# A change to a kernel

A Trainium2 kernel in raw Bass. Each change is traced through the code before it is run; then its result is given, and at the end why.

## The inputs

From the reference program:

~~~python
D_MODEL = 1024
BATCH = 1
SEQ = 512
DEPTH = 2
N_META = 16
D_FF = 2816
NORM_EPS = 1e-6
NEG_INF = -1e30
SWA_Q_HEADS = 8
SWA_KV_HEADS = 2
SWA_HEAD_DIM = 64
SWA_WINDOW = 128
SWA_BLOCK = 128
REL_BUCKETS = 32
REL_MAX_DIST = 128
SWA_Q_DIM = SWA_Q_HEADS * SWA_HEAD_DIM
SWA_KV_DIM = SWA_KV_HEADS * SWA_HEAD_DIM
DN_HEADS = 4
DN_HEAD_DIM = 128
DN_DIM = DN_HEADS * DN_HEAD_DIM
DN_CONV = 4
DN_CHUNK = 64
GLA_HEADS = 4
GLA_KEY_DIM = D_MODEL // 2
GLA_VAL_DIM = D_MODEL
GLA_GATE_RANK = 16
GLA_GATE_NORM = 16.0
GLA_CHUNK = 64
N_EVEN = (DEPTH + 1) // 2
N_ODD = DEPTH // 2
EVEN_IN_SIZES = (SWA_Q_DIM, SWA_KV_DIM, SWA_KV_DIM, DN_DIM, DN_DIM, DN_DIM, DN_DIM, DN_HEADS, DN_HEADS)
EVEN_IN_DIM = sum(EVEN_IN_SIZES)
EVEN_MIX_DIM = SWA_Q_DIM + DN_DIM
ODD_IN_SIZES = (GLA_KEY_DIM, GLA_KEY_DIM, GLA_VAL_DIM, GLA_VAL_DIM, GLA_GATE_RANK)
ODD_IN_DIM = sum(ODD_IN_SIZES)
kernel_name = "hybrid_swa_deltanet_gla_macaron"
_drawn_inputs = setup_inputs
def setup_inputs(seed: int = 0) -> dict:
    key = jax.random.key(seed)
    ks = jax.random.split(key, 24)
    f32 = jnp.float32
    def nrm(k, shape, fan_in):
        return jax.random.normal(k, shape, f32) * fan_in ** -0.5
    dt = jnp.exp(jax.random.uniform(ks[10], (N_EVEN, DN_HEADS), f32) * (math.log(0.1) - math.log(0.001))
                 + math.log(0.001))
    return {
        "x": jax.random.normal(ks[0], (BATCH, SEQ, D_MODEL), f32),
        "meta_tokens": jax.random.normal(ks[1], (N_META, D_MODEL), f32),
        "norm_w": 1.0 + 0.02 * jax.random.normal(ks[2], (DEPTH, 6, D_MODEL), f32),
        "ffn_w_gate": nrm(ks[3], (DEPTH, 2, D_MODEL, D_FF), D_MODEL),
        "ffn_w_up": nrm(ks[4], (DEPTH, 2, D_MODEL, D_FF), D_MODEL),
        "ffn_w_down": nrm(ks[5], (DEPTH, 2, D_FF, D_MODEL), D_FF),
        "rel_bias_table": 0.5 * jax.random.normal(ks[6], (REL_BUCKETS, SWA_Q_HEADS), f32),
        "even_w_in": nrm(ks[7], (N_EVEN, D_MODEL, EVEN_IN_DIM), D_MODEL),
        "even_conv_w": nrm(ks[8], (N_EVEN, DN_CONV, 3 * DN_DIM), DN_CONV),
        "swa_sinks": jax.random.normal(ks[9], (N_EVEN, SWA_Q_HEADS), f32),
        "dn_a_log": jnp.log(jax.random.uniform(ks[11], (N_EVEN, DN_HEADS), f32, 1.0, 16.0)),
        "dn_dt_bias": dt + jnp.log(-jnp.expm1(-dt)),
        "dn_norm_w": 1.0 + 0.02 * jax.random.normal(ks[12], (N_EVEN, DN_HEAD_DIM), f32),
        "even_w_out": nrm(ks[13], (N_EVEN, EVEN_MIX_DIM, D_MODEL), EVEN_MIX_DIM),
        "odd_w_in": nrm(ks[14], (N_ODD, D_MODEL, ODD_IN_DIM), D_MODEL),
        "gla_w_gate_up": nrm(ks[15], (N_ODD, GLA_GATE_RANK, GLA_KEY_DIM), GLA_GATE_RANK),
        "gla_b_gate": 0.1 * jax.random.normal(ks[16], (N_ODD, GLA_KEY_DIM), f32),
        "gla_norm_w": 1.0 + 0.02 * jax.random.normal(ks[17], (N_ODD, GLA_VAL_DIM // GLA_HEADS), f32),
        "odd_w_out": nrm(ks[18], (N_ODD, GLA_VAL_DIM, D_MODEL), GLA_VAL_DIM),
    }
def setup_inputs(seed=0):
    import zlib
    import numpy as np
    out = dict(_drawn_inputs(seed))
    spreads = {}
    factors = {'swa_sinks': 4.274, 'dn_norm_w': 3.105, 'gla_norm_w': 5.699}
    for name, (base, spread) in spreads.items():
        noise = np.random.default_rng([zlib.crc32(name.encode()), seed]).standard_normal(out[name].shape)
        drawn = base * np.exp(spread * noise) if base else spread * noise
        out[name] = __import__('jax').numpy.asarray(drawn.astype(out[name].dtype))
    for name, factor in factors.items():
        out[name] = (out[name] * factor).astype(out[name].dtype)
    return out
~~~

## The kernel

This version passes the check below. Parts that the changes do not touch are left out, as marked.

~~~python
from contextlib import ExitStack
import numpy as np
import concourse.bass as bass
from concourse import mybir
ACT = mybir.ActivationFunctionType
ALU = mybir.AluOpType
AX = mybir.AxisListType
F32 = mybir.dt.float32
F32R = mybir.dt.float32r
P = 128
META = 16
SEQ = 512
TOK = META + SEQ
D = 1024
DT = D // P
FF = 2816
FT = FF // P
FH = FT // 2
# ... lines 19 to 22 left out
QH, KVH, HD = 8, 2, 64
GRP = QH // KVH
NBLK = SEQ // P
DH = 4
CONV = 4
GH = 4
# ... lines 29 to 34 stand in the diff
RANK = 16
DN_DIM = 128
CONST_LOADS = 11
# ... lines 38 to 40 left out
TAIL = "tail"
# ... lines 42 to 70 left out
        cols = first + np.arange(len(rel))
# ... lines 72 to 85 left out
class Phase:
    def __init__(self, kind, layer, slots, cols, before, ffn=None):
        self.kind, self.layer, self.slots, self.cols, self.ffn = kind, layer, slots, cols, ffn
        self.slot0 = before["slots"]
        self.evac0 = before["evac"]
        self.f0 = before["f"]
        self.x0 = before["x"]
        self.a0 = before["a"]
        before["slots"] += slots
        if kind in ("gu", "in"):
            before["evac"] += slots
        if kind == "gu":
            before["a"] += slots // 2
# ... lines 99 to 112 stand in the diff
def plan(stop=None):
    n = {"slots": 0, "evac": 0, "f": 0, "x": 0, "a": 0}
    steps = []
    norms = 0
    sums = 0
# ... lines 118 to 124 stand in the diff
            n["x"] += DT
    norm(0, None, 0, False, FULL)
    for layer in range(2):
        cols = FULL
        for ffn in range(2):
            if ffn:
                cols = TAIL if layer else FULL
            steps.append(("dense", Phase("gu", layer, 2 * FT, cols, n, ffn=ffn)))
# ... lines 133 to 149 left out
def halves(cols):
    if cols == TAIL:
        return [(META, SEQ)]
    return [(0, HALF), (HALF, HALF)]
def token_cols(tile, cols):
    if cols == TAIL:
        return tile[:, META:TOK]
    return tile.rearrange("p (a b) -> p a b", a=2)
# ... lines 158 to 164 stand in the diff
            step.after = next((s for k, s in steps[at:] if k == "norm"), None)
    return steps
class Core:
    def __init__(self, nc, ctx, steps):
        self.nc, self.steps = nc, steps
        self.phases = [s for kind, s in steps if kind == "dense"]
        last = [s for kind, s in steps if kind == "norm"][-1]
        self.h_total = last.h0 + DT
        def sb(name, shape, dt=F32):
            return ctx.enter_context(nc.sbuf_tensor(name, shape, dt))
        def sem(name):
            return ctx.enter_context(nc.semaphore(name))
        self.h = sb("h", [P, DT, TOK])
        self.w_hl = sb("w_hl", [P, RING, 2, FH * P], F32R)
        self.stage = sb("stage", [P, 2, FH * P])
        self.rinv = sb("rinv", [P, TOK])
        self.sq_sum = sb("sq_sum", [P, TOK])
        self.t_gate = sb("t_gate", [P, TOK])
        self.t_up = sb("t_up", [P, TOK])
        self.ident = sb("ident", [P, P])
        self.ones = sb("ones", [P, P])
        self.norm_cols = sb("norm_cols", [P, 12 * DT])
# ... lines 187 to 192 stand in the diff
        self.acts = sb("acts", [P, 2, FT, TOK], F32R)
        self.psum = ctx.enter_context(nc.psum_tensor("psum", [P, 8, 512], F32))
        self.f_down = self.at("f_down", [P, DT, TOK], self.x_at)
        self.f_mix = self.at("f_mix", [P, DT, TOK], self.arena)
        at = self.arena
        def rows_at(name, rows, width):
            nonlocal at
            buf = self.at(name, [rows, width], at)
# ... lines 201 to 219 left out
        self.f_out = sem("f_out")
        self.sq_made = sem("sq_made")
        self.sq_added = sem("sq_added")
        self.sum_ready = sem("sum_ready")
# ... lines 224 to 229 stand in the diff
        self.consts_in = sem("consts_in")
        self.consts_set = sem("consts_set")
        self.cols_ready = sem("cols_ready")
# ... lines 233 to 236 left out
        self.out_flip = sem("out_flip")
        self.out_left = sem("out_left")
        self.out_right = sem("out_right")
# ... lines 240 to 245 stand in the diff
    def at(self, name, shape, offset, dt=F32):
        return self.nc.alloc_sbuf_tensor_at(name, shape, dt, offset=offset)
    def slot_kind(self, g):
        for p in self.phases:
            if p.slot0 <= g < p.slot0 + p.slots:
                if p.kind == "in" and g == p.slot0 + p.slots - 1:
                    return DT, RANK if p.layer else EVEN_GATES
                return (FH if p.kind == "down" else DT), P
        return None
class Slot:
    def __init__(self, phase, i, u, off=0):
        self.i, self.u, self.off = i, u, off
        self.base = phase.slot0 + u + off
        self.local = i * RING + (u + off)
        self.ring = self.base % RING
        self.stage = self.base % 2
        self.pair = self.ring
        self.peeled = isinstance(i, int)
        self.twice = phase.twice
# ... lines 265 to 270 left out
def walk(core, phase, engine, step, ahead=0):
# ... lines 272 to 286 left out
def split_hi(core, act, slot, kind):
    act.wait_ge(core.w_landed[slot.stage], slot.landed())
    if not slot.peeled or slot.count() > RING:
        act.wait_ge(core.slot_used, slot.count(RING))
    act.activation(weights(core.w_hl[:, slot.ring, 0, :], *kind), weights(core.stage[:, slot.stage, :], *kind),
                   ACT.Copy).then_inc(core.w_hi, 1)
def split_lo(core, dve, slot, kind):
# ... lines 294 to 296 left out
def split_ahead(core, engine, half, phase, i, u):
    slot = Slot(phase, i, u, AHEAD)
    g = phase.slot0 + (i * RING if isinstance(i, int) else RING) + u + AHEAD
    kind = core.slot_kind(g)
    if kind:
        half(core, engine, slot, kind)
# ... lines 303 to 305 left out
    for kind, phase in core.steps:
# ... lines 307 to 313 left out
def load_slot(core, sp, a, phase, i, u):
# ... lines 315 to 321 left out
    elif phase.kind == "down":
        w = a["ffn_w_down"][phase.layer, phase.ffn]
        half = u % 2
# ... lines 325 to 331 left out
    tiles = FH if phase.kind == "down" else DT
# ... lines 333 to 342 left out
    for part, moved in ((0, 0), (0, 1), (1, 0)):
        lhs = core.w_hl[:, slot.ring, part, w_tile * P:(w_tile + 1) * P]
        for b, (t0, n) in enumerate(halves(phase.cols)):
# ... lines 346 to 349 left out
def tensor_dense(core, pe, phase):
# ... lines 351 to 353 left out
    if phase.kind == "down":
        def step(i, u):
# ... lines 356 to 359 left out
            if u % 2 == 0:
                if isinstance(i, int) and i == 0:
                    pe.wait_ge(k.scaled, phase.evac0 - RING + 1 + u)
                else:
                    pe.wait_ge(k.f_out, m + (phase.f0 - 1))
            for kk in range(FH):
                kt = (u % 2) * FH + kk
                if isinstance(i, int) and i == 0 and u < 2:
                    pe.wait_ge(k.act_lo, phase.a0 - FT + kt + 1)
                op = products(k, pe, phase, slot, kt, kk, k.acts, kt == 0, kt == FT - 1)
            op.then_inc(k.slot_used, 1)
        walk(k, phase, pe, step)
        return
    early = phase.kind != "out"
    if early:
        group = [Slot(phase, 0, u) for u in range(RING - 1)]
        for slot in group:
            weights_ready(slot)
            slot.out_pair = slot.pair
        for kt in range(DT):
            pe.wait_ge(k.x_lo, phase.x0 - DT + kt + 1)
            for slot in group:
# ... lines 382 to 387 stand in the diff
    def step(i, u):
        if early and isinstance(i, int) and i == 0 and u < RING - 1:
            return
# ... lines 391 to 397 stand in the diff
                pe.wait_ge(k.scaled, i * RING + (u + phase.evac0 - RING + 1))
        for kt in range(DT):
            op = products(k, pe, phase, slot, kt, kt, k.x_hl, kt == 0, kt == DT - 1)
        op.then_inc(k.slot_used, 1)
    walk(k, phase, pe, step)
def token_sum(core, pe, norm, n):
    pe.wait_ge(core.sq_added, DT * (n + 1))
    for b, (t0, w) in enumerate(halves(norm.cols)):
# ... lines 406 to 411 stand in the diff
    pe.wait_ge(k.consts_in, 16 * CONST_LOADS)
    pe.transpose(k.psum[:, 0, 0:12 * DT], k.rows_norm[0:12 * DT, :], k.ident[0:12 * DT, 0:12 * DT])
    pe.transpose(k.psum[:, 1, 0:VEC_ROWS], k.rows_vec[0:VEC_ROWS, :], k.ident[0:VEC_ROWS, 0:VEC_ROWS])
    pe.matmul(k.psum[0:QH, 2, 0:512], k.table[:], k.bucket_hot[:, 0:512], start=True, stop=True)
    pe.matmul(k.psum[0:QH, 3, 0:V_ALL - 512], k.table[:], k.bucket_hot[:, 512:V_ALL], start=True,
              stop=True).then_inc(k.cols_flip, 1)
    pe.wait_ge(k.tok_in, 32)
    for kt in range(DT):
        pair = (kt + 2) % RING
        if kt >= 2:
            pe.wait_ge(k.h_new, max(kt - RING + 1, 1))
            pe.wait_ge(k.cols_ready, 4)
        pe.transpose(k.psum[:, 2 * pair, 0:META], k.rows_meta[0:META, kt * P:(kt + 1) * P], k.ident[0:META, 0:META])
        for b in range(NBLK):
            at = META + b * P if b < 2 else (b - 2) * P
            op = pe.transpose(k.psum[:, 2 * pair + b // 2, at:at + P], k.rows_x[:, b, kt * P:(kt + 1) * P], k.ident[:])
        op.then_inc(k.tok_flip, 1)
    pe.wait_ge(k.h_new, DT)
    for kind, step in k.steps:
        if kind == "dense":
# ... lines 432 to 439 stand in the diff
            odd_tensor(k, pe, step)
    for b in range(NBLK):
# ... lines 442 to 444 left out
        for kt in range(DT):
# ... lines 446 to 452 left out
def bank_cols(core, pair, cols):
    if cols == TAIL:
        return core.psum[:, 2 * pair, 0:SEQ]
    return core.psum[:, 2 * pair:2 * pair + 2, 0:HALF]
def root(core, act, norm, n, half):
    k = core
    act.wait_ge(k.sum_ready, n + 1)
# ... lines 460 to 469 stand in the diff
        act.wait_ge(k.h_new, norm.h0 + kt + 1)
        tile = k.h[:, kt, norm.t0:TOK]
        col = norm.pre_col + kt
        act.activation(k.x_hl[:, 0, kt, norm.t0:TOK], tile, ACT.Copy,
                       scale=k.norm_cols[:, col:col + 1]).then_inc(k.x_hi, 1)
        if kt >= 2:
# ... lines 476 to 486 stand in the diff
            if u % 2 == 0:
                act.wait_ge(k.scaled, slot.local + (phase.evac0 + 1))
                act.activation(token_cols(k.t_gate[:, :], phase.cols), token_cols(k.t_gate[:, :], phase.cols),
                               ACT.Silu).then_inc(k.gate_silu, 1)
            else:
                act.wait_ge(k.act_full, t + (phase.a0 + 1))
                act.activation(token_cols(tile_at(k.acts[:, 0], t), phase.cols), token_cols(k.t_up[:, :], phase.cols),
                               ACT.Copy).then_inc(k.act_hi, 1)
        elif phase.kind == "down" and u % 2:
            pair = (phase.slot0 + u - 1) % RING
            result_tile(k, act, phase, slot, pair, i * 2 + u // 2, u // 2, k.f_down)
        elif phase.kind == "out":
            result_tile(k, act, phase, slot, slot.pair, slot.local, u % 2, k.f_mix)
    walk(k, phase, act, step, AHEAD)
def tile_at(buf, t):
    if isinstance(t, int):
        return buf[:, t, :]
    return buf[:, bass.ds(t, 1), :].rearrange("p a t -> p (a t)")
def result_tile(core, act, phase, slot, pair, m, odd, buf):
    k, norm = core, phase.after
    src = bank_cols(k, pair, phase.cols)
    act.wait_ge(k.slot_used, slot.count())
    if not (isinstance(m, int) and m < 2):
        act.wait_ge(k.sq_added, m + (DT * norm.post_sum - 1))
    squares = k.t_up if odd else k.t_gate
    act.activation(token_cols(squares[:, :], phase.cols), src, ACT.Square).then_inc(k.sq_made, 1)
    col = norm.post_col + m
    scale = k.norm_cols[:, col:col + 1] if isinstance(m, int) else k.norm_cols[:, bass.ds(col, 1)]
    act.activation(token_cols(tile_at(buf, m), phase.cols), src, ACT.Copy, scale=scale).then_inc(k.f_out, 1)
def scalar_program(core, act):
    k = core
    act.wait_ge(k.cols_flip, 1)
    act.activation(k.norm_cols[:, :], k.psum[:, 0, 0:12 * DT], ACT.Copy).then_inc(k.cols_ready, 1)
    act.activation(k.vec_cols[:, 0:VEC_ROWS], k.psum[:, 1, 0:VEC_ROWS], ACT.Copy).then_inc(k.cols_ready, 1)
    act.activation(k.bias_row[0:QH, 0:512], k.psum[0:QH, 2, 0:512], ACT.Copy).then_inc(k.cols_ready, 1)
    act.activation(k.bias_row[0:QH, 512:V_ALL], k.psum[0:QH, 3, 0:V_ALL - 512], ACT.Copy).then_inc(k.cols_ready, 1)
# ... lines 523 to 526 left out
    for kind, step in k.steps:
# ... lines 528 to 535 left out
    for b in range(NBLK):
        act.wait_ge(k.out_flip, 2 * b + 1)
        act.activation(k.rows_out[:, b, 0:512], k.psum[:, 4 * (b % 2), :], ACT.Copy).then_inc(k.out_left, 1)
def vector_norm(core, dve, norm):
# ... lines 540 to 550 stand in the diff
        dve.scalar_tensor_tensor(k.x_hl[:, 1, kt, t0:TOK], k.h[:, kt, t0:TOK], k.norm_cols[:, col:col + 1],
                                 k.x_hl[:, 0, kt, t0:TOK].bitcast(F32), ALU.mult, ALU.subtract).then_inc(k.x_lo, 1)
    for kt in range(DT):
        if norm.post_sum is not None:
            if kt == 0:
# ... lines 556 to 567 stand in the diff
    k = core
    def step(i, u):
        slot = Slot(phase, i, u)
        src = bank_cols(k, slot.pair, phase.cols)
        rinv = token_cols(k.rinv[:, :], phase.cols)
        if phase.kind not in ("gu", "in"):
# ... lines 574 to 581 stand in the diff
            if slot.peeled and slot.local == phase.slots - 1:
                rows = RANK if phase.layer else EVEN_GATES
            if slot.peeled:
                tile = k.proj[phase.layer][0:rows, slot.local, :]
                src = k.psum[0:rows, 2 * slot.pair:2 * slot.pair + 2, 0:HALF]
                rinv = token_cols(k.rinv[0:rows, :], phase.cols)
            else:
                tile = tile_at(k.proj[phase.layer], slot.local)
            dve.tensor_tensor(token_cols(tile, FULL), src, rinv, ALU.mult).then_inc(k.scaled, 1)
        elif u % 2 == 0:
            dve.tensor_tensor(token_cols(k.t_gate[:, :], phase.cols), src, rinv, ALU.mult).then_inc(k.scaled, 1)
        else:
# ... lines 594 to 597 left out
            dve.tensor_tensor(up, src, rinv, ALU.mult).then_inc(k.scaled, 1)
# ... lines 599 to 609 left out
def vector_program(core, dve):
    k = core
    dve.memset(k.ones[:, :], 1.0).then_inc(k.consts_set, 1)
    dve.memset(k.eps[:, 0:1], EPS).then_inc(k.consts_set, 1)
    dve.memset(k.eps[:, 1:2], 4 * EPS).then_inc(k.consts_set, 1)
    dve.memset(k.eps[:, 2:3], DN_DIM * EPS).then_inc(k.consts_set, 1)
    dve.memset(k.table[BUCKETS:BUCKETS + 1, :], MASKED).then_inc(k.consts_set, 1)
    for kt in range(DT):
        pair = (kt + 2) % RING
        dve.wait_ge(k.tok_flip, kt + 1)
        dve.tensor_copy(k.h[:, kt, 0:META + 2 * P], k.psum[:, 2 * pair, 0:META + 2 * P])
        dve.tensor_copy(k.h[:, kt, META + 2 * P:TOK], k.psum[:, 2 * pair + 1, 0:2 * P]).then_inc(k.h_new, 1)
    for u in range(AHEAD):
        split_lo(k, dve, Slot(k.phases[0], 0, u), (DT, P))
    for kind, step in k.steps:
        if kind == "dense":
            vector_dense(k, dve, step)
        elif kind == "norm":
            vector_norm(k, dve, step)
        elif step.layer == 0:
            even_vector(k, dve, step)
        else:
            odd_vector(k, dve, step)
    for b in range(NBLK):
        dve.wait_ge(k.out_flip, 2 * b + 2)
        dve.tensor_copy(k.rows_out[:, b, 512:D], k.psum[:, 4 * (b % 2) + 1, :]).then_inc(k.out_right, 1)
def add_squares(core, pool, n, cols):
    k = core
    t0 = META if cols == TAIL else 0
    for m in range(DT):
        buf = (k.t_up if m % 2 else k.t_gate)[:, t0:TOK]
        if m == 0:
            if n:
                pool.wait_ge(k.sum_ready, n)
            pool.wait_ge(k.sq_made, DT * n + 1)
            pool.tensor_copy(k.sq_sum[:, t0:TOK], buf).then_inc(k.sq_added, 1)
        else:
# ... lines 647 to 652 stand in the diff
        (k.ident[:, :], a["masks"][:, C_ID:C_ID + P]),
        (k.rows_norm[0:12 * DT, :], a["norm_w"].rearrange("l n (k p) -> (l n k) p", p=P)),
        (k.rows_vec[0:48, :], a["even_conv_w"][0].rearrange("c (k p) -> (c k) p", p=P)),
# ... lines 656 to 662 left out
        (k.heads[:, QH + DH:QH + 2 * DH], a["dn_dt_bias"][0:1, :].broadcast_to([P, DH])),
# ... lines 664 to 666 left out
        pool.dma_start(dst, src).then_inc(k.consts_in, 16)
    pool.wait_ge(k.cols_ready, 4)
    pool.dma_start(a["bias_scratch"], k.bias_row[0:QH, :]).then_inc(k.bias_stored, 16)
    for kind, step in k.steps:
        if kind == "norm":
# ... lines 672 to 677 stand in the diff
        elif kind == "mix":
            odd_gpsimd(k, pool, step, a)
    pool.wait_ge(k.bias_stored, 16)
Q_TILE, K_TILE, V_TILE, DN_TILE, Z_TILE, GATE_TILE = 0, 4, 5, 6, 18, 22
# ... lines 682 to 684 left out
class Even:
    def __init__(self, core):
        at, a, x = core.at, core.arena, core.x_at
# ... lines 688 to 693 left out
        self.bias = at("bias", [P, QH, BANDS], tail)
# ... lines 695 to 742 left out
        self.spread_set = core.sem("e_spread_set")
# ... lines 744 to 792 left out
def even_gpsimd(core, pool, mix, a):
    k, e = core, core.even
    pool.wait_ge(k.slot_used, mix.slots)
# ... lines 796 to 811 left out
def even_tensor(core, pe, mix):
# ... lines 813 to 815 left out
    for c, (t0, n) in enumerate(BLOCKS):
# ... lines 817 to 831 left out
        t0, n = BLOCKS[b]
# ... lines 833 to 843 left out
    for i, (b, kv) in enumerate(UNITS):
        if i + 1 < len(UNITS):
            scores(i + 1)
        t0, n = BLOCKS[b]
# ... lines 848 to 861 left out
        for odd in range(2):
            out = ps[HD * odd:HD * (odd + 1), 7, :].rearrange("p (g q) -> p g q", q=P)[:, 0:2, 0:n]
            for j, w in enumerate(pieces):
                block = 0 if j == 0 else (1 if b == 1 else b - 2 + j)
# ... lines 866 to 870 left out
def even_scalar(core, act, mix):
# ... lines 872 to 874 left out
    act.activation(e.v_rows[0:META, 0, :], ps[0:META, 4, 0:P], ACT.Copy).then_inc(e.v_rows_set, 1)
    act.activation(e.v_rows[:, 1:4, :], ps[:, 4, P:4 * P].rearrange("p (c d) -> p c d", d=P), ACT.Copy)\
        .then_inc(e.v_rows_set, 1)
    act.activation(e.v_rows[:, 4, :], ps[:, 5, 0:P], ACT.Copy).then_inc(e.v_rows_set, 1)
    for t in range(3 * DH):
        conv_first(k, e, act, t, mix)
    for i, (b, kv) in enumerate(UNITS):
# ... lines 882 to 893 left out
        act.activation(spread_cols(e.probs_t[0:META, i % 2, 0, :], n), spread_cols(ps[0:META, 4, :], n),
                       ACT.Copy).then_inc(e.p_copied, 1)
# ... lines 896 to 898 left out
        else:
            act.activation(st[:, 3, 0:1], st[:, 3, 0:1], ACT.Copy).then_inc(e.p_copied, 1)
        act.wait_ge(e.o_made, i + 1)
        t0 = BLOCKS[b][0]
        act.activation(e.o_swa[:, 2 * kv:2 * kv + 2, t0:t0 + n],
                       ps[:, 7, :].rearrange("p (g q) -> p g q", q=P)[:, 0:2, 0:n], ACT.Copy).then_inc(e.o_copied, 1)
# ... lines 905 to 907 left out
def conv_first(k, e, act, t, mix):
# ... lines 909 to 911 left out
    act.activation(e.conv[:, t, :], e.proj[:, DN_TILE + t, :], ACT.Copy,
                   scale=k.vec_cols[:, col:col + 1]).then_inc(e.conv_first, 1)
def conv_taps(k, e, dve, pair):
    for back in range(1, CONV):
        for t in (2 * pair, 2 * pair + 1):
# ... lines 917 to 923 left out
            dve.scalar_tensor_tensor(out, e.proj[:, DN_TILE + t, 0:TOK - back], k.vec_cols[:, col:col + 1], out,
                                     ALU.mult, ALU.add).then_inc(e.conv_tap, 1)
def even_vector(core, dve, mix):
    k, e = core, core.even
    ps = k.psum
    for h in range(QH):
        dve.wait_ge(e.bias_flip, h + 1)
        dve.tensor_copy(e.bias[:, h, :], ps[:, h % 4, 0:BANDS]).then_inc(e.bias_set, 1)
# ... lines 932 to 935 left out
    scale = HD ** -0.5
    steps = 0
    for i, (b, kv) in enumerate(UNITS):
# ... lines 939 to 957 left out
        dve.tensor_reduce(st[:, 0, :], sc[:, :, 0:width], AX.X, ALU.max).then_inc(e.swa_dve, 1)
# ... lines 959 to 966 left out
        dve.tensor_tensor(st[:, 4, :], st[:, 2, :], st[:, 3, :], ALU.add).then_inc(e.swa_dve, 1)
        dve.wait_ge(e.swa_dve, 5 * i + 4)
        dve.reciprocal(st[:, 5, :], st[:, 4, :]).then_inc(e.swa_dve, 1)
# ... lines 970 to 976 left out
LEVEL_ITEMS = [(lv, c) for lv in range(1, LEVELS) for c in range(NBLK + 1) if (1 << lv) < BLOCKS[c][1]]
class Chain:
    def __init__(self, engine, sem):
        self.engine, self.sem, self.n = engine, sem, 0
# ... lines 981 to 993 left out
def even_gpsimd_delta(k, e, pool):
    pool.wait_ge(e.masks_in, 32)
    pool.wait_ge(e.gates_set, 1)
    for c, (t0, n) in enumerate(BLOCKS):
        for q, (mask, gate) in enumerate(SPREADS):
# ... lines 999 to 1002 left out
            pool.tensor_tensor(heads_view(e.wide[:, j % 2, :], n, n), over_heads(m, n, n),
                               along(e.gates[0:n, gate, c, :], n, n), ALU.mult).then_inc(e.spread_set, 1)
    for c, (t0, n) in enumerate(BLOCKS):
# ... lines 1006 to 1008 left out
        buf = k.t_up if c % 2 else k.t_gate
        pool.tensor_tensor(heads_view(buf[:, 0:DH * P], n, n), heads_view(e.a_t[:, c], n, n),
                           over_heads(e.masks[0:n, M_LVL, 0:n], n, n), ALU.mult).then_inc(e.level_mask, 1)
    for j, (lv, c) in enumerate(LEVEL_ITEMS):
        n = BLOCKS[c][1]
        at = j + NBLK + 1
# ... lines 1015 to 1018 left out
        buf = k.t_up if at % 2 else k.t_gate
# ... lines 1020 to 1022 left out
    for c, (t0, n) in enumerate(BLOCKS):
# ... lines 1024 to 1027 left out
def even_tensor_delta(k, e, pe, mix):
    ps = k.psum
    pe.wait_ge(e.p_copied, 2 * len(UNITS))
    for c, (t0, n) in enumerate(BLOCKS):
# ... lines 1032 to 1037 left out
        for c, (t0, n) in enumerate(BLOCKS):
# ... lines 1039 to 1041 left out
    for c, (t0, n) in enumerate(BLOCKS):
        for q in range(4):
            pe.wait_ge(e.spread_set, 4 * c + q + 1)
# ... lines 1045 to 1064 left out
    for c, (t0, n) in enumerate(BLOCKS):
# ... lines 1066 to 1072 left out
    def middle(j):
# ... lines 1074 to 1076 left out
        before = [i for i, (_, other) in enumerate(LEVEL_ITEMS[:j]) if other == c]
        if before:
            pe.wait_ge(e.x_set, before[-1] + 1)
        if j >= 2:
            pe.wait_ge(e.x_mid_set, j - 1)
        buf = k.t_up if (NBLK + 1 + j) % 2 else k.t_gate
# ... lines 1083 to 1101 left out
    for c, (t0, n) in enumerate(BLOCKS):
# ... lines 1103 to 1129 left out
    for c, (t0, n) in enumerate(BLOCKS):
# ... lines 1131 to 1153 left out
    for c, (t0, n) in enumerate(BLOCKS):
# ... lines 1155 to 1159 left out
def even_scalar_delta(k, e, act, mix):
    ps = k.psum
    for t in range(3 * DH):
        act.wait_ge(e.conv_tap, 2 * (CONV - 1) * (t // 2) + 2 * (CONV - 2) + t % 2 + 1)
        act.activation(e.conv[:, t, :], e.conv[:, t, :], ACT.Silu).then_inc(e.conv_done, 1)
        if t < 2 * DH:
# ... lines 1166 to 1168 left out
            act.activation((k.t_up if t % 2 else k.t_gate)[:, :], e.conv[:, t, :], ACT.Square).then_inc(e.conv_sq, 1)
    for h in range(DH):
        act.activation(e.proj[:, Z_TILE + h, :], e.proj[:, Z_TILE + h, :], ACT.Silu).then_inc(e.z_silu, 1)
    g = e.gates
    act.wait_ge(e.gates_raw, 3)
    act.activation(g[:, G_B], g[:, G_B], ACT.Exp, scale=-1.0).then_inc(e.gates_act, 1)
# ... lines 1175 to 1177 left out
    act.activation(g[:, G_A], g[:, G_A], ACT.Ln, bias=k.ones[:, 0:1]).then_inc(e.gates_act, 1)
    act.wait_ge(e.gates_raw, 4)
    act.activation(g[:, G_RQ], g[:, G_SQ], ACT.Sqrt, bias=k.eps[:, 2:3], scale=float(DN_DIM)).then_inc(e.gates_act, 1)
    act.activation(g[:, G_RK], g[:, G_SK], ACT.Sqrt, bias=k.eps[:, 0:1]).then_inc(e.gates_act, 1)
    for c, (t0, n) in enumerate(BLOCKS):
# ... lines 1183 to 1193 left out
    for c, (t0, n) in enumerate(BLOCKS):
# ... lines 1195 to 1197 left out
    for j, (lv, c) in enumerate(LEVEL_ITEMS):
        n = BLOCKS[c][1]
        act.wait_ge(e.x_mid, j + 1)
        before = [i for i, (_, other) in enumerate(LEVEL_ITEMS[:j]) if other == c]
        if before:
            act.wait_ge(e.x_step, before[-1] + 1)
# ... lines 1204 to 1206 left out
    for c, (t0, n) in enumerate(BLOCKS):
# ... lines 1208 to 1213 left out
    for c, (t0, n) in enumerate(BLOCKS):
# ... lines 1215 to 1219 left out
        act.activation(e.o_dn[:, :, t0:t0 + n], src, ACT.Copy).then_inc(e.o_dn_set, 1)
    act.wait_ge(e.o_sums, NBLK + 1)
    act.activation(g[0:META, G_SQ, 0], ps[0:META, 6, 0:DH], ACT.Sqrt, bias=k.eps[0:META, 0:1], scale=1.0 / DN_DIM)
    act.activation(g[:, G_SQ, 1:], ps[:, 6, DH:(NBLK + 1) * DH].rearrange("p (c h) -> p c h", h=DH), ACT.Sqrt,
                   bias=k.eps[:, 0:1], scale=1.0 / DN_DIM).then_inc(e.o_roots, 1)
    for kt in range(DT):
# ... lines 1226 to 1230 left out
        act.activation(k.x_hl[:, 0, kt, :], tile, ACT.Copy).then_inc(k.x_hi, 1)
def even_vector_delta(k, e, dve, mix):
# ... lines 1233 to 1257 left out
    dve.reciprocal(g[:, G_RQ:G_RQ + 2], g[:, G_RQ:G_RQ + 2]).then_inc(e.gates_set, 1)
    dve.wait_ge(e.masks_in, 32)
    for c, (t0, n) in enumerate(BLOCKS):
# ... lines 1261 to 1295 left out
    for c, (t0, n) in enumerate(BLOCKS):
        dve.wait_ge(e.level_mask, c + 1)
        buf = k.t_up if c % 2 else k.t_gate
        dve.tensor_tensor(heads_view(e.inv_t[:, c], n, n), over_heads(k.ident[0:n, 0:n], n, n),
                          heads_view(buf[:, 0:DH * P], n, n), ALU.subtract).then_inc(e.x_first, 1)
# ... lines 1301 to 1307 left out
    for c, (t0, n) in enumerate(BLOCKS):
# ... lines 1309 to 1319 left out
    for c, (t0, n) in enumerate(BLOCKS):
# ... lines 1321 to 1336 left out
    dve.reciprocal(g[:, G_SK], g[:, G_SQ]).then_inc(e.o_gates, 1)
    dve.wait_ge(e.o_dn_set, NBLK + 1)
    for c, (t0, n) in enumerate(BLOCKS):
# ... lines 1340 to 1348 left out
    for kt in range(DT):
        dve.wait_ge(k.x_hi, mix.x0 + kt + 1)
# ... lines 1351 to 1353 left out
VD = 2 * P
NORM_GATE = 16.0
CHUNKS = [(0, 0, 0, META)] + [(1 + s // 2, CH * (s % 2), META + s * CH, CH) for s in range(SEQ // CH)]
class Odd:
    def __init__(self, core):
        at, a, x = core.at, core.arena, core.x_at
# ... lines 1360 to 1363 left out
        self.squares = at("gla_squares", [P, 2, 2 * GH, P], free)
# ... lines 1365 to 1369 left out
        self.cols = at("gla_cols", [P, 2 * NBLK * GH + GH * len(CHUNKS)], free + 11 * tile + 16384)
# ... lines 1371 to 1409 left out
def odd_gpsimd(core, pool, mix, a):
    k, o = core, core.odd
    pool.wait_ge(k.slot_used, mix.slots)
# ... lines 1413 to 1421 left out
def odd_tensor(core, pe, mix):
# ... lines 1423 to 1427 left out
        for b, (t0, n) in enumerate(halves(FULL)):
# ... lines 1429 to 1432 left out
    for c, (t0, n) in enumerate(BLOCKS):
# ... lines 1434 to 1440 left out
    for c, (t0, n) in enumerate(BLOCKS):
# ... lines 1442 to 1463 left out
    for s, (c, r0, t0, n) in enumerate(CHUNKS):
# ... lines 1465 to 1491 left out
    for c in range(NBLK):
# ... lines 1493 to 1495 left out
        pe.matmul(ps[:, c % 2, :], k.ones[:], o.diag[:, c % 2, :], start=True, stop=True).then_inc(o.s_diag_used, 1)
def chunk_ends(tile):
    return tile[:, META:TOK].rearrange("p (s t) -> p s t", t=CH)[:, :, CH - 1:CH]
def odd_scalar(core, act, mix):
    k, o = core, core.odd
    ps, proj = k.psum, o.proj
    for h in range(GH):
        act.wait_ge(o.s_gate_lin, h + 1)
        act.activation(token_cols(o.ex[:, h, :], FULL), bank_cols(k, h, FULL), ACT.Identity,
                       bias=k.vec_cols[:, 48 + h:49 + h]).then_inc(o.s_gate_x, 1)
    for pair in range(GH // 2):
# ... lines 1507 to 1511 left out
        for h in heads:
            u = o.ex[:, 4 + h % 2, :]
            act.wait_ge(o.s_gate_exp, h + 1)
            act.activation(u, u, ACT.Ln, bias=k.ones[:, 0:1]).then_inc(o.s_gate_log, 1)
# ... lines 1516 to 1518 left out
        for h in heads:
            cum, scale = o.ex[:, h, :], 1.0 / NORM_GATE
# ... lines 1521 to 1529 left out
            act.activation(u, u, ACT.Exp, scale=scale).then_inc(o.s_grown, 1)
        for c in ((2, 3) if pair == 0 else (4,)):
            value_rows(k, o, act, c)
    for c, (t0, n) in enumerate(BLOCKS):
        act.wait_ge(o.s_k_flip, c + 1)
        act.activation(o.k_rows[0:n, c, :], ps[0:n, 4 + c % 2, :], ACT.Copy).then_inc(o.s_k_set, 1)
    for j in range(2 * GH):
        g = proj[:, GG + j, META:TOK]
        act.activation(g, g, ACT.Silu).then_inc(o.s_g_silu, 1)
    for s, (c, r0, t0, n) in enumerate(CHUNKS):
# ... lines 1540 to 1545 left out
        act.activation(o.squares[:, c % 2, :, r0:r0 + n], src, ACT.Square).then_inc(o.s_o_sq, 1)
        act.activation(proj[:, GV:GV + 2 * GH, t0:t0 + n], src, ACT.Copy).then_inc(o.s_o_set, 1)
    act.wait_ge(o.s_o_sums, NBLK)
    act.activation(o.roots, ps[:, 6, 0:NBLK * GH].rearrange("p (c h) -> p c h", h=GH), ACT.Sqrt, bias=k.eps[:, 0:1],
                   scale=1.0 / VD).then_inc(o.s_o_roots, 1)
    for kt in range(DT):
        act.wait_ge(o.s_o_full, kt + 1)
        act.activation(k.x_hl[:, 0, kt, META:TOK], proj[:, GV + kt, META:TOK], ACT.Copy).then_inc(k.x_hi, 1)
def value_rows(k, o, act, c):
    n = BLOCKS[c][1]
    act.wait_ge(o.s_v_flip, c + 1)
    act.activation(o.v_rows[0:n, c, :].rearrange("p (b q) -> p b q", b=2), k.psum[0:n, 2 * (c % 2):2 * (c % 2) + 2, :],
                   ACT.Copy).then_inc(o.s_v_set, 1)
def odd_vector(core, dve, mix):
# ... lines 1560 to 1562 left out
    for pair in range(GH // 2):
# ... lines 1564 to 1574 left out
        for h in heads:
            x, u = o.ex[:, h, :], o.ex[:, 4 + h % 2, :]
            dve.wait_ge(o.s_gate_min, h + 1)
            dve.tensor_tensor_scan(x, o.keep[:, :], x, 0.0, ALU.mult, ALU.add).then_inc(o.s_cum, 1)
# ... lines 1579 to 1613 left out
    dve.reciprocal(o.inverse, o.roots).then_inc(o.s_o_inverse, 1)
# ... lines 1615 to 1617 left out
        t0 = META + c * P
# ... lines 1619 to 1628 left out
    for kt in range(DT):
        if kt + 1 < DT:
            gated(kt + 1)
        dve.wait_ge(k.x_hi, mix.x0 + kt + 1)
# ... lines 1633 to 1637 left out
def trunk(nc, a, stop=None):
    steps = linked(plan(stop))
    with ExitStack() as ctx:
        core = Core(nc, ctx, steps)
        block = ctx.enter_context(nc.Block())
# ... lines 1643 to 1665 left out
    arrays.update(masks=masks, bucket_hot=hot, scan_keep=scan)
# ... lines 1667 to 1673 left out
~~~

## The check

Each version is built for the chip and then run in the instruction-level simulator with its race detector on. The run must end, and the outputs must be finite and agree with the reference within bounds. A version can fail by a data race, a semaphore race, a deadlock, NaN or inf, wrong values, a read of memory that it has not written, or a refusal by the build. The simulator fills memory that was never written with NaN and refuses most reads of bytes that still belong to an earlier tile.

## Change 1, to the kernel above

~~~diff
--- before.py
+++ after.py
@@ -29,6 +29,7 @@
 CH = 64
 RING = 4
 AHEAD = 3
+POOL_SCALES = 3
 EVEN_TILES = 22
 EVEN_GATES = 2 * DH
 ODD_TILES = 24
@@ -99,14 +100,17 @@
         if kind in ("down", "out"):
             before["f"] += DT
 class Norm:
-    def __init__(self, layer, post, pre, half, cols, h0, x0, sum0, pair, last):
+    def __init__(self, layer, post, pre, half, cols, h0, x0, sum0, pair, last, sum_pair):
         self.post_col = None if post is None else (6 * layer + post) * DT
         self.pre_col = None if pre is None else (6 * layer + pre) * DT
         self.half, self.cols, self.h0, self.x0, self.pair, self.last = half, cols, h0, x0, pair, last
         self.f0 = h0 - DT
         self.post_sum = None if post is None else sum0
         self.pre_sum = None if pre is None else sum0 + (post is not None)
+        self.posts = h0 // DT - 1
+        self.sum_pair = sum_pair
         self.t0 = META if cols == TAIL else 0
+        self.blocks, self.block = (SEQ // P, P) if cols == TAIL else (6, TOK // 6)
 class Mix:
     def __init__(self, layer, x0, evac0, slots):
         self.layer, self.x0, self.evac0, self.slots = layer, x0, evac0, slots
@@ -118,7 +122,8 @@
     def norm(layer, post, pre, half, cols, last=False):
         nonlocal norms, sums
         steps.append(("norm", Norm(layer, post, pre, half, cols, h0=norms * DT, x0=n["x"], sum0=sums,
-                                   pair=(n["slots"] + RING - 1) % RING, last=last)))
+                                   pair=(n["slots"] + RING - 1) % RING, last=last,
+                                   sum_pair=(n["slots"] + (RING - 1 if half else RING - 2)) % RING)))
         norms += 1
         sums += (post is not None) + (pre is not None)
         if pre is not None:
@@ -158,7 +163,12 @@
 def linked(steps):
     queries = [s.slot0 for k, s in steps if k == "dense" and s.kind == "in" and s.layer == 0]
     twice = [first + t for first in queries for t in range(QH // KVH)]
+    inverses = 0
     for at, (kind, step) in enumerate(steps):
+        if kind == "norm" and step.pre_sum is not None:
+            step.next = steps[at + 1][1]
+            step.inverses = inverses
+            inverses += 1
         if kind == "dense":
             step.before = next((s for k, s in reversed(steps[:at]) if k == "norm"), None)
             step.twice = twice
@@ -187,6 +197,7 @@
         self.vec_cols = sb("vec_cols", [P, 64])
         self.heads = sb("heads", [P, QH + 2 * DH])
         self.eps = sb("eps", [P, 4])
+        self.by_token = sb("by_token", [P, 2, 6])
         self.x_at = (nc.sbuf_base + 31) // 32 * 32
         self.x_hl = sb("x_hl", [P, 2, DT, TOK], F32R)
         self.arena = (nc.sbuf_base + 31) // 32 * 32
@@ -224,6 +235,12 @@
         self.root_ready = sem("root_ready")
         self.rinv_ready = sem("rinv_ready")
         self.f_scaled = sem("f_scaled")
+        self.f_scaled_pool = sem("f_scaled_pool")
+        self.inverse_ready = sem("inverse_ready")
+        self.spread_set = sem("spread_set")
+        self.spread_ready = sem("spread_ready")
+        self.spread_copied = sem("spread_copied")
+        self.table_set = sem("table_set")
         self.h_new = sem("h_new")
         self.x_hi = sem("x_hi")
         self.x_lo = sem("x_lo")
@@ -240,6 +257,7 @@
         self.out_stored = sem("out_stored")
         self.w_landed = [sem("w_landed_0"), sem("w_landed_1")]
         self.sem = sem
+        self.tables = 0
         self.even = Even(self)
         self.odd = Odd(self)
         self.proj = [self.even.proj, self.odd.proj]
@@ -382,6 +400,9 @@
                 op = products(k, pe, phase, slot, kt, kt, k.x_hl, kt == 0, kt == DT - 1)
                 if kt == DT - 1:
                     op.then_inc(k.slot_used, 1)
+        if phase.before.post_sum is not None:
+            pe.wait_ge(k.f_scaled, phase.before.posts * (DT - POOL_SCALES) + DT - POOL_SCALES)
+            pe.wait_ge(k.spread_copied, phase.before.posts + 1)
         token_sum(k, pe, phase.before, phase.before.pre_sum)
     else:
         pe.wait_ge(k.x_lo, phase.x0)
@@ -391,7 +412,9 @@
         slot = Slot(phase, i, u)
         slot.out_pair = slot.pair
         weights_ready(slot)
-        if not (isinstance(i, int) and i == 0):
+        if early and isinstance(i, int) and i == 0:
+            pe.wait_ge(k.root_ready, phase.before.pre_sum + 1)
+        elif not (isinstance(i, int) and i == 0):
             if phase.kind == "out":
                 pe.wait_ge(k.f_out, i * RING + (u + phase.f0 - RING + 1))
             else:
@@ -406,6 +429,29 @@
         op = pe.matmul(core.psum[:, 2 * norm.pair + b, 0:w], core.ones[:], core.sq_sum[:, t0:t0 + w],
                        start=True, stop=True)
     op.then_inc(core.sum_ready, 1)
+def token_factors(core, pe, norm):
+    k, n = core, norm.post_sum
+    squares = (k.sq_sum, k.t_up)
+    pe.wait_ge(k.f_out, norm.f0 + (DT if norm.half else DT - 1))
+    for part, buf in enumerate(squares):
+        if part == 0:
+            pe.wait_ge(k.sq_added, DT * (n + 1) - 1)
+        else:
+            pe.wait_ge(k.sq_made, DT * (n + 1))
+        for c in range(norm.blocks):
+            t0 = norm.t0 + c * norm.block
+            at = part * norm.blocks + c
+            op = pe.matmul(k.psum[0:norm.block, 2 * norm.sum_pair, at:at + 1], buf[:, t0:t0 + norm.block],
+                           k.ones[:, 0:1], start=True, stop=True)
+    op.then_inc(k.sum_ready, 1)
+    pe.wait_ge(k.spread_set, norm.posts + 1)
+    pe.wait_ge(k.f_out, norm.f0 + DT)
+    cols = norm.blocks * norm.block
+    for b, (t0, w) in enumerate(halves(norm.cols)):
+        at = b * cols // len(halves(norm.cols))
+        op = pe.matmul(k.psum[:, 2 * norm.pair + b, 0:w], k.ones[0:norm.block, :], k.t_gate[0:norm.block, at:at + w],
+                       start=True, stop=True)
+    op.then_inc(k.spread_ready, 1)
 def tensor_program(core, pe):
     k = core
     pe.wait_ge(k.consts_set, 5)
@@ -432,8 +478,7 @@
             tensor_dense(k, pe, step)
         elif kind == "norm":
             if step.post_sum is not None:
-                pe.wait_ge(k.f_out, step.f0 + DT)
-                token_sum(k, pe, step, step.post_sum)
+                token_factors(k, pe, step)
         elif step.layer == 0:
             even_tensor(k, pe, step)
         else:
@@ -460,10 +505,22 @@
     act.activation(token_cols(k.rinv[:, :], norm.cols), bank_cols(k, norm.pair, norm.cols), ACT.Sqrt,
                    bias=k.eps[:, 1:2] if half else k.eps[:, 0:1],
                    scale=(4.0 if half else 1.0) / D).then_inc(k.root_ready, 1)
+def load_table(core, act, func):
+    core.tables += 1
+    if core.tables > 1:
+        act.wait_ge(core.table_set, core.tables - 1)
+    act.activation(core.eps[0:1, 3:4], core.eps[0:1, 0:1], func).then_inc(core.table_set, 1)
 def scalar_norm(core, act, norm):
     k = core
     if norm.post_sum is not None:
-        root(k, act, norm, norm.post_sum, norm.half)
+        act.wait_ge(k.inverse_ready, 2 * norm.posts + 1)
+        act.activation(k.by_token[0:norm.block, 0, 0:norm.blocks], k.by_token[0:norm.block, 1, 0:norm.blocks], ACT.Sqrt,
+                       bias=k.eps[0:norm.block, 1:2] if norm.half else k.eps[0:norm.block, 0:1],
+                       scale=(4.0 if norm.half else 1.0) / D).then_inc(k.root_ready, 1)
+        if norm.pre_sum is not None:
+            act.wait_ge(k.spread_ready, norm.posts + 1)
+            act.activation(token_cols(k.rinv[:, :], norm.cols), bank_cols(k, norm.pair, norm.cols), ACT.Copy)\
+                .then_inc(k.spread_copied, 1)
     if norm.pre_sum is None:
         return
     for kt in range(DT):
@@ -476,11 +533,18 @@
             act.wait_ge(k.sq_added, DT * norm.pre_sum + kt - 1)
         buf = k.t_up if kt % 2 else k.t_gate
         act.activation(buf[:, norm.t0:TOK], tile, ACT.Square).then_inc(k.sq_made, 1)
+    split_ahead(k, act, split_hi, norm.next, 0, 0)
     root(k, act, norm, norm.pre_sum, False)
+    if norm.next.kind == "gu":
+        load_table(k, act, ACT.Silu)
 def scalar_dense(core, act, phase):
     k = core
+    early = phase.kind in ("gu", "in")
+    if not early:
+        load_table(k, act, ACT.Sqrt)
     def step(i, u):
-        split_ahead(k, act, split_hi, phase, i, u)
+        if not (early and isinstance(i, int) and i + u == 0):
+            split_ahead(k, act, split_hi, phase, i, u)
         slot = Slot(phase, i, u)
         if phase.kind == "gu":
             t = i * 2 + u // 2
@@ -540,11 +604,26 @@
     k, t0 = core, norm.t0
     if norm.post_sum is not None:
         f = k.f_down if norm.half else k.f_mix
+        n, blocks = norm.block, norm.blocks
+        dve.wait_ge(k.sum_ready, norm.post_sum + 1)
+        part = k.psum[0:n, 2 * norm.sum_pair, 0:2 * blocks]
+        dve.tensor_reduce(k.by_token[0:n, 1, 0:blocks], part.rearrange("p (a b) -> p b a", a=2), AX.X, ALU.add)\
+           .then_inc(k.inverse_ready, 1)
         dve.wait_ge(k.root_ready, norm.post_sum + 1)
-        dve.reciprocal(k.rinv[:, t0:TOK], k.rinv[:, t0:TOK]).then_inc(k.rinv_ready, 1)
-        dve.wait_ge(k.rinv_ready, norm.post_sum + 1)
+        dve.reciprocal(k.by_token[0:n, 0, 0:blocks], k.by_token[0:n, 0, 0:blocks]).then_inc(k.inverse_ready, 1)
+        dve.wait_ge(k.inverse_ready, 2 * norm.posts + 2)
+        dve.tensor_tensor(k.t_gate[0:n, 0:blocks * n].rearrange("p (b q) -> p b q", q=n),
+                          k.ident[0:n, 0:n].unsqueeze(1).broadcast_to([n, blocks, n]),
+                          k.by_token[0:n, 0, 0:blocks].unsqueeze(2).broadcast_to([n, blocks, n]), ALU.mult)\
+           .then_inc(k.spread_set, 1)
+        dve.wait_ge(k.spread_ready, norm.posts + 1)
+        shared = POOL_SCALES if norm.pre_sum is not None else 0
+        scaled0 = norm.posts * (DT - POOL_SCALES)
     def scale_f(kt):
-        dve.tensor_tensor(f[:, kt, t0:TOK], f[:, kt, t0:TOK], k.rinv[:, t0:TOK], ALU.mult).then_inc(k.f_scaled, 1)
+        if kt >= DT - shared:
+            return
+        tile = token_cols(f[:, kt, :], norm.cols)
+        dve.tensor_tensor(tile, tile, bank_cols(k, norm.pair, norm.cols), ALU.mult).then_inc(k.f_scaled, 1)
     def lo(kt):
         dve.wait_ge(k.x_hi, norm.x0 + kt + 1)
         col = norm.pre_col + kt
@@ -556,12 +635,16 @@
                 scale_f(0)
             if kt + 1 < DT:
                 scale_f(kt + 1)
-            dve.wait_ge(k.f_scaled, norm.f0 + kt + 1)
+            if kt < DT - shared:
+                dve.wait_ge(k.f_scaled, scaled0 + kt + 1)
+            else:
+                dve.wait_ge(k.f_scaled_pool, norm.posts * POOL_SCALES + kt - (DT - POOL_SCALES) + 1)
             dve.tensor_tensor(k.h[:, kt, t0:TOK], k.h[:, kt, t0:TOK], f[:, kt, t0:TOK], ALU.add).then_inc(k.h_new, 1)
         if norm.pre_sum is not None and kt:
             lo(kt - 1)
     if norm.pre_sum is not None:
         lo(DT - 1)
+        split_ahead(k, dve, split_lo, norm.next, 0, 0)
         dve.wait_ge(k.root_ready, norm.pre_sum + 1)
         dve.reciprocal(k.rinv[:, t0:TOK], k.rinv[:, t0:TOK]).then_inc(k.rinv_ready, 1)
 def vector_dense(core, dve, phase):
@@ -574,8 +657,7 @@
             split_ahead(k, dve, split_lo, phase, i, u)
             return
         if slot.peeled and slot.local == 0:
-            split_ahead(k, dve, split_lo, phase, i, u)
-            dve.wait_ge(k.rinv_ready, phase.before.pre_sum + 1)
+            dve.wait_ge(k.rinv_ready, phase.before.inverses + 1)
         dve.wait_ge(k.slot_used, slot.count())
         if phase.kind == "in":
             rows = P
@@ -647,6 +729,13 @@
             pool.wait_ge(k.sq_made, DT * n + m + 1)
             pool.wait_ge(k.sq_added, DT * n + m)
             pool.tensor_tensor(k.sq_sum[:, t0:TOK], k.sq_sum[:, t0:TOK], buf, ALU.add).then_inc(k.sq_added, 1)
+def scale_results(core, pool, norm):
+    k = core
+    pool.wait_ge(k.spread_copied, norm.posts + 1)
+    f = k.f_down if norm.half else k.f_mix
+    for kt in range(DT - POOL_SCALES, DT):
+        tile = f[:, kt, norm.t0:TOK]
+        pool.tensor_tensor(tile, tile, k.rinv[:, norm.t0:TOK], ALU.mult).then_inc(k.f_scaled_pool, 1)
 def gpsimd_program(core, pool, a):
     k = core
     rows = [
@@ -672,6 +761,8 @@
             if step.post_sum is not None:
                 add_squares(k, pool, step.post_sum, step.cols)
             if step.pre_sum is not None:
+                if step.post_sum is not None:
+                    scale_results(k, pool, step)
                 add_squares(k, pool, step.pre_sum, step.cols)
         elif kind == "mix" and step.layer == 0:
             even_gpsimd(k, pool, step, a)
~~~

### Trace

1. Diff in order.
- Constant `POOL_SCALES = 3`.
- `Norm` gains `posts`, `sum_pair`, `blocks, block` (6 of 88 tokens, or 4 of 128).
- `plan` computes `sum_pair`; `linked` sets `step.next` and `step.inverses`.
- `by_token` is a [128, 2, 6] SBUF tensor, and six semaphores are added.
- `tensor_dense` waits on `f_scaled`, `spread_copied` and `root_ready`.
- `token_factors` replaces `token_sum` for the post norm. It reads `sq_sum`, `t_up`, `ones`, `t_gate`, and writes banks of `sum_pair` and `pair`.
- ScalarE gets `load_table` on `eps[0:1, 3:4]`, a root on `by_token`, a copy into `rinv`, and a moved `split_ahead`.
- VectorE gets the reduce, the reciprocal, the diagonal spread into `t_gate`, and five scaled tiles read from PSUM.
- GpSimd gets `scale_results` for tiles 5 to 7 of `f`. `add_squares` shows only as context, unaltered.

2. Norm numbers. The first norm has post None, pre_sum 0, h0 0, posts -1. The second follows the first "down": h0 = 8, f0 = 0, post_sum 1, pre_sum 2, posts 0. `scaled0` is 0 and PE's `f_scaled` wait is 0 + 5. VectorE scales tiles 0 to 4 and makes exactly five increments, so the counts meet. The next post norm has posts 1 and waits for 10. The last norm has `shared` 0 and waits to `scaled0 + 8`, which its eight scales reach.

3. Banks. Is `sum_pair` free when PE writes it? With `half`, `sum_pair` equals `pair`, which is slots-1 mod 4. In "down" the result pairs come from `(phase.slot0 + u - 1) % RING` with u odd, and PE has first waited for `f_out` at f0 + 8. With "out", `sum_pair` holds tile 6, and `f_out` at f0 + 7 covers it. Both are closed by `pe.wait_ge(k.f_out, norm.f0 + (DT if norm.half else DT - 1))`. The spread overwrites the sums bank only after `spread_set`, which follows VectorE's reduce.

4. Operand legality. The per-token matmul has stationary [128, 88], moving [128, 1] and output [88, 1] in one bank, so it fits one 2 KiB bank. `part` has 12 columns, and `rearrange("p (a b) -> p b a", a=2)` pairs column c with 6 + c. The diagonal needs 6 × 88 = 528 columns and `t_gate` has 528. VectorE's scaling has one PSUM input and one SBUF input, which the Trainium skill's PSUM page permits. `scale_results` touches only SBUF.

5. What is summed per token? `squares = (k.sq_sum, k.t_up)`: part 0 is meant to hold tiles 0 to 6, and part 1 tile 7, whose square goes to `t_up` because it is odd. The waits are `pe.wait_ge(k.sq_added, DT * (n + 1) - 1)`, then `pe.wait_ge(k.sq_made, DT * (n + 1))`. With n = 1 they are `sq_added` 15 and `sq_made` 16. So does GpSimd stop at tile 6?

6. `add_squares` runs `for m in range(DT)`, still called by `add_squares(k, pool, step.post_sum, step.cols)`. With n = 1:
- m = 0 waits `sq_made` 9, copies `t_gate` into `sq_sum`; `sq_added` becomes 9.
- m = 6 raises `sq_added` to 15.
- m = 7 waits `sq_made` 16 and `sq_added` 15, then runs `pool.tensor_tensor(k.sq_sum[:, t0:TOK], k.sq_sum[:, t0:TOK], buf, ALU.add)` and raises `sq_added` to 16.
GpSimd therefore does not stop. At `sq_added` 15 and `sq_made` 16, both the m = 7 write of `sq_sum` and PE's part 0 read of the same bytes are released.

7. Is there an order from another side? For write before read, PE would have to wait for `sq_added` 16. Its preceding waits are `f_out` 8 and `sq_added` 15, and `f_out` comes from ScalarE, whose `result_tile` waits for `sq_added` only up to m + 7 = 14. For read before write, GpSimd would have to wait on `sum_ready` 2 ahead of m = 7. Its only `sum_ready` wait is in m = 0, for n. Neither direction exists. The overview page of the Trainium skill says that engines run in parallel and are ordered only by semaphores, so this is a conflicting pair with nothing between. The removed `token_sum(k, pe, step, step.post_sum)` had waited for `DT * (n + 1)`, that is 16, so a previously closed order has been opened.

8. Values. Where the write lands before some matmul's read, tile 7 enters twice, once through `sq_sum` and once through `t_up`. Where it lands later, the sum is right. That would be a secondary numerical effect.

9. A knock-on. Does the pre norm's ScalarE square at kt = 1 overwrite `t_up` while GpSimd's m = 7 still reads it? ScalarE waits `sq_added` only for kt >= 2, and kt = 1 waits `h_new` 10. That comes from VectorE after `spread_ready`, a chain that carries `sq_added` 15 only. VectorE's tiles 0 and 1 do not wait on GpSimd. This is a second unordered pair on printed lines, though wide in time.

10. Deadlock check on what precedes. The moved ScalarE split makes slot slot0 + 3, needing `slot_used` at slot0, which earlier phases supply. PE's early group uses only slots 0 to 2, whose splits came earlier. VectorE splits its low half before the reciprocal. PE then waits `root_ready` at pre_sum + 1, and each post and pre root raises that count by one. `load_table` waits only on its own previous increment. No cycle appears.

11. Remaining places. `rinv` is read by `scale_results` and rewritten by the pre root. ScalarE has by then waited `h_new` for tile 7, which follows `f_scaled_pool`, so that closes. `t_gate` is rewritten by VectorE's spread after `sum_ready`, behind PE's wait for `sq_added` 15, which includes GpSimd's last `t_gate` read at m = 6. That closes as well.

12. Weighing. The `sq_sum` pair of steps 6 and 7 exists in every post norm, the earliest being the one after the first "down", before any output is compared. It is unordered on every schedule, so a race detector should meet it ahead of the double counting. Nothing refused by the build or stalled was found earlier. The forecast is a data race on `sq_sum` between GpSimd's eighth add and PE's per-token matmuls.

Verdict before the run: it fails with a data race (chance of passing: 4 in 100).

### Result

The version failed with a data race.

~~~text
RaceCondition: Single-core race (core 0)
READ(sq_sum) without proper synchronization with prior op WRITE(sq_sum) which is Pool instruction #33, but this READ is only synchronized with Pool instructions through #32.
Prior Instruction I-11645 :  PL TensorTensor wait:S[sq_added]>=15 out=[dt.float32@sq_sum_set:[[528, 128], [1, 528]]] in=[dt.float32@sq_sum_set:[[528, 128], [1, 528]], dt.float32@t_up_set:[[528, 128], [1, 528]]] op=AluOpType.add  update:S[sq_added]++1
Current Instruction I-1762 :  PE Matmult wait:S[sq_added]>=15 out=[dt.float32@psum_set+3072:[[4096, 88], [1, 1]]] in=[dt.float32@ones_set:[[128, 128], [1, 1]], dt.float32@sq_sum_set:[[528, 128], [1, 88]]] start_tensor_calc=True stop_tensor_calc=True tile_size=(128, 128) tile_position=(0, 0) 
~~~

## Why change 1 failed

Another version passed the same check. Against the failing version (the hunks that bear on the fault; 5 others are left out):

~~~diff
--- before.py
+++ after.py
@@ -107,8 +107,11 @@
         self.f0 = h0 - DT
         self.post_sum = None if post is None else sum0
         self.pre_sum = None if pre is None else sum0 + (post is not None)
-        self.posts = h0 // DT - 1
+        self.posts = max(h0 // DT - 1, 0)
+        self.post_added = None if post is None else DT * sum0 - self.posts
+        self.pre_added = None if pre is None else DT * self.pre_sum - (self.posts + (post is not None))
         self.sum_pair = sum_pair
+        self.copy_pair = None if pre is None else (pair + RING - 1) % RING
         self.t0 = META if cols == TAIL else 0
         self.blocks, self.block = (SEQ // P, P) if cols == TAIL else (6, TOK // 6)
 class Mix:
@@ -424,7 +428,7 @@
         op.then_inc(k.slot_used, 1)
     walk(k, phase, pe, step)
 def token_sum(core, pe, norm, n):
-    pe.wait_ge(core.sq_added, DT * (n + 1))
+    pe.wait_ge(core.sq_added, norm.pre_added + DT)
     for b, (t0, w) in enumerate(halves(norm.cols)):
         op = pe.matmul(core.psum[:, 2 * norm.pair + b, 0:w], core.ones[:], core.sq_sum[:, t0:t0 + w],
                        start=True, stop=True)
@@ -435,7 +439,7 @@
     pe.wait_ge(k.f_out, norm.f0 + (DT if norm.half else DT - 1))
     for part, buf in enumerate(squares):
         if part == 0:
-            pe.wait_ge(k.sq_added, DT * (n + 1) - 1)
+            pe.wait_ge(k.sq_added, norm.post_added + DT - 1)
         else:
             pe.wait_ge(k.sq_made, DT * (n + 1))
         for c in range(norm.blocks):
@@ -530,7 +537,7 @@
         act.activation(k.x_hl[:, 0, kt, norm.t0:TOK], tile, ACT.Copy,
                        scale=k.norm_cols[:, col:col + 1]).then_inc(k.x_hi, 1)
         if kt >= 2:
-            act.wait_ge(k.sq_added, DT * norm.pre_sum + kt - 1)
+            act.wait_ge(k.sq_added, norm.pre_added + kt - 1)
         buf = k.t_up if kt % 2 else k.t_gate
         act.activation(buf[:, norm.t0:TOK], tile, ACT.Square).then_inc(k.sq_made, 1)
     split_ahead(k, act, split_hi, norm.next, 0, 0)
@@ -571,7 +578,7 @@
     src = bank_cols(k, pair, phase.cols)
     act.wait_ge(k.slot_used, slot.count())
     if not (isinstance(m, int) and m < 2):
-        act.wait_ge(k.sq_added, m + (DT * norm.post_sum - 1))
+        act.wait_ge(k.sq_added, m + (norm.post_added - 1))
     squares = k.t_up if odd else k.t_gate
     act.activation(token_cols(squares[:, :], phase.cols), src, ACT.Square).then_inc(k.sq_made, 1)
     col = norm.post_col + m
@@ -715,10 +722,10 @@
     for b in range(NBLK):
         dve.wait_ge(k.out_flip, 2 * b + 2)
         dve.tensor_copy(k.rows_out[:, b, 512:D], k.psum[:, 4 * (b % 2) + 1, :]).then_inc(k.out_right, 1)
-def add_squares(core, pool, n, cols):
+def add_squares(core, pool, n, cols, added, tiles):
     k = core
     t0 = META if cols == TAIL else 0
-    for m in range(DT):
+    for m in range(tiles):
         buf = (k.t_up if m % 2 else k.t_gate)[:, t0:TOK]
         if m == 0:
             if n:
@@ -727,7 +734,7 @@
             pool.tensor_copy(k.sq_sum[:, t0:TOK], buf).then_inc(k.sq_added, 1)
         else:
             pool.wait_ge(k.sq_made, DT * n + m + 1)
-            pool.wait_ge(k.sq_added, DT * n + m)
+            pool.wait_ge(k.sq_added, added + m)
             pool.tensor_tensor(k.sq_sum[:, t0:TOK], k.sq_sum[:, t0:TOK], buf, ALU.add).then_inc(k.sq_added, 1)
 def scale_results(core, pool, norm):
     k = core
@@ -759,11 +766,11 @@
     for kind, step in k.steps:
         if kind == "norm":
             if step.post_sum is not None:
-                add_squares(k, pool, step.post_sum, step.cols)
+                add_squares(k, pool, step.post_sum, step.cols, step.post_added, DT - 1)
             if step.pre_sum is not None:
                 if step.post_sum is not None:
                     scale_results(k, pool, step)
-                add_squares(k, pool, step.pre_sum, step.cols)
+                add_squares(k, pool, step.pre_sum, step.cols, step.pre_added, DT)
         elif kind == "mix" and step.layer == 0:
             even_gpsimd(k, pool, step, a)
         elif kind == "mix":
~~~

PE and Pool conflict over `sq_sum`. `token_factors` takes part 0 as tiles 0 to 6 and waits `pe.wait_ge(k.sq_added, DT * (n + 1) - 1)`. With n = 1 that is 15. `add_squares` still runs `for m in range(DT)`. At m = 7 it waits `sq_made` 16 and `sq_added` 15, then writes `sq_sum` again.

The value 15 therefore releases both PE's reads and Pool's eighth add. Both printed instructions carry `S[sq_added]>=15`, and the message says PE is synchronized only through Pool instruction #32 while the write is #33. The replaced `token_sum` call waited for `DT * (n + 1)`, 16, which covered that add.

The repair cures it. `range(tiles)` with `DT - 1` removes the eighth add of post norms, so tile 7 comes only from `t_up`. `post_added` and `pre_added` rebase the counts, because each post norm now adds seven: the first post norm starts at 8, and its pre norm at 15.

The rule comes from the message and from the Trainium skill's overview page: engines run in parallel, and unsynchronized concurrent access is a real hazard. A chip could be harmed too, since reads that see the eighth add count tile 7 twice (not run).

The trace in hindsight. The forecast was right. Steps 6 and 7 decided it: `add_squares` still runs eight trips, and nothing else orders the eighth against PE. 

The message confirms the pair. Step 8's double count and step 9's second pair, on `t_up`, are not run. The passing version lacks the latter: Pool's last post-norm read of `t_up` is at m = 5, below PE's wait.

Step 10's `slot_used` count rested on the left-out `count` method.

The trace missed one place. In the failing version ScalarE's `Copy` and VectorE's `scale_f` both read `norm.pair` after the same `spread_ready`, with no order between them. The Trainium skill's PSUM page counts two engines' reads of one bank and quadrant as a collision (not run).

To carry over. When a consumer is changed to take a partial sum and the last term from elsewhere, check that the producer's loop really stops there. A consumer's wait lowered by one no longer covers the producer's last write, which may be released at that same count.
